# A change to a kernel

A Trainium2 kernel in raw Bass. Each change is traced through the code before it is run; then its result is given, and at the end why.

## The inputs

From the reference program:

~~~python
D_MODEL = 1024
BATCH = 1
SEQ = 512
DEPTH = 2
N_MEM = 256
N_HEADS = 4
HEAD_DIM = 64
BRANCH_W = N_HEADS * HEAD_DIM
N_BRANCH = 5
ROPE_THETA = 500000.0
ROT_64 = 16
ROT_32 = 8
Q_BLOCK = 128
IDX_HEADS = 8
IDX_DIM = 32
TOPK_MAX = 256
MOBA_BLOCK = 256
MOBA_TOPK = 3
MOBA_Q_CHUNK = 64
DIFF_DIM = 32
Q_LORA = 256
KV_LORA = 128
MLA_NOPE = 64
MLA_ROPE = 32
MLA_V = 64
DN_ALPHA = (2 * DEPTH) ** 0.25
DN_BETA = (8 * DEPTH) ** -0.25
LN_EPS = 1e-5
RMS_EPS = 1e-6
IN_LAYOUT = (
    ("a_q", BRANCH_W), ("a_k", BRANCH_W), ("a_v", BRANCH_W),
    ("i_q", IDX_HEADS * IDX_DIM), ("i_k", IDX_DIM), ("i_w", IDX_HEADS),
    ("b_q", BRANCH_W), ("b_k", BRANCH_W), ("b_v", BRANCH_W),
    ("c_q", BRANCH_W), ("c_k", BRANCH_W), ("c_v", BRANCH_W),
    ("d_cq", Q_LORA), ("d_ckv", KV_LORA), ("d_kr", MLA_ROPE),
    ("e_q", BRANCH_W),
    ("z", N_BRANCH * BRANCH_W),
    ("g", N_BRANCH * D_MODEL),
)
IN_WIDTH = sum(s for _, s in IN_LAYOUT)
def setup_inputs(seed: int = 0) -> dict:
    key = jax.random.key(seed)
    ks = jax.random.split(key, 16)
    f32 = jnp.float32
    def nrm(k, shape, scale):
        return jax.random.normal(k, shape, f32) * scale
    return {
        "x": nrm(ks[0], (BATCH, SEQ, D_MODEL), 1.0),
        "mem": nrm(ks[1], (BATCH, N_MEM, D_MODEL), 1.0),
        "ln0_g": 1.0 + nrm(ks[2], (D_MODEL,), 0.02),
        "ln0_b": nrm(ks[3], (D_MODEL,), 0.02),
        "w_in": nrm(ks[4], (DEPTH, D_MODEL, IN_WIDTH), D_MODEL ** -0.5),
        "mla_q_norm": 1.0 + nrm(ks[5], (DEPTH, Q_LORA), 0.02),
        "w_uq": nrm(ks[6], (DEPTH, Q_LORA, N_HEADS * (MLA_NOPE + MLA_ROPE)), Q_LORA ** -0.5),
        "mla_kv_norm": 1.0 + nrm(ks[7], (DEPTH, KV_LORA), 0.02),
        "w_ukv": nrm(ks[8], (DEPTH, KV_LORA, N_HEADS * (MLA_NOPE + MLA_V)), KV_LORA ** -0.5),
        "diff_lam": nrm(ks[9], (DEPTH, 4, DIFF_DIM), 0.1),
        "diff_norm": 1.0 + nrm(ks[10], (DEPTH, 2 * DIFF_DIM), 0.02),
        "w_mem_kv": nrm(ks[11], (DEPTH, D_MODEL, 2 * BRANCH_W), D_MODEL ** -0.5),
        "w_branch": nrm(ks[12], (DEPTH, N_BRANCH, BRANCH_W, D_MODEL), BRANCH_W ** -0.5 * DN_BETA),
        "w_out": nrm(ks[13], (DEPTH, D_MODEL, D_MODEL), D_MODEL ** -0.5 * DN_BETA),
        "ln_g": 1.0 + nrm(ks[14], (DEPTH, D_MODEL), 0.02),
        "ln_b": nrm(ks[15], (DEPTH, D_MODEL), 0.02),
    }
def setup_inputs(seed=0):
    import zlib
    import numpy as np
    out = dict(_drawn_inputs(seed))
    spreads = {}
    factors = {'mem': 7.104,
     'ln0_g': 2.775,
     'ln0_b': 2.668,
     'mla_q_norm': 8.0,
     'w_uq': 5.112,
     'mla_kv_norm': 8.0,
     'w_ukv': 3.924,
     'diff_lam': 8.0,
     'diff_norm': 8.0,
     'w_mem_kv': 6.735}
    for name, (base, spread) in spreads.items():
        noise = np.random.default_rng([zlib.crc32(name.encode()), seed]).standard_normal(out[name].shape)
        drawn = base * np.exp(spread * noise) if base else spread * noise
        out[name] = __import__('jax').numpy.asarray(drawn.astype(out[name].dtype))
    for name, factor in factors.items():
        out[name] = (out[name] * factor).astype(out[name].dtype)
    return out
~~~

## The kernel

This version passes the check below. Parts that the changes do not touch are left out, as marked.

~~~python
from contextlib import ExitStack
import numpy as np
import concourse.bass as bass
from concourse import mybir
F32 = mybir.dt.float32
F32R = mybir.dt.float32r
ALU = mybir.AluOpType
ACT = mybir.ActivationFunctionType
AX = mybir.AxisListType
P = 128
D = 1024
T = 512
DEPTH = 2
NT = T // P
KD = D // P
MEM = 256
NH = 4
HD = 64
BW = NH * HD
N_BRANCH = 5
IH, ID = 8, 32
TOPK = min(256, T // 4)
ROUNDS = TOPK // 8
QL, KVL = 256, 128
MR = 32
ROPE_THETA = 500000.0
ALPHA = (2 * DEPTH) ** 0.25
LN_EPS = 1e-5
RMS_EPS = 1e-6
MASKED = -1.0e30
TAKEN = -3.0e38
NAMES = [("a_q", BW), ("a_k", BW), ("a_v", BW), ("i_q", IH * ID), ("i_k", ID), ("i_w", IH),
         ("b_q", BW), ("b_k", BW), ("b_v", BW), ("c_q", BW), ("c_k", BW), ("c_v", BW),
         ("d_cq", QL), ("d_ckv", KVL), ("d_kr", MR), ("e_q", BW), ("z", N_BRANCH * BW), ("g", N_BRANCH * D)]
OFF = {}
# ... lines 36 to 39 left out
IN_WIDTH = _at
BRANCH = {b: i for i, b in enumerate("ABCDE")}
SCALE = {"A": HD ** -0.5, "B": HD ** -0.5, "C": (HD // 2) ** -0.5, "D": (HD + MR) ** -0.5, "E": HD ** -0.5}
UNITS = NT * NH
CHUNKS = {
# ... lines 45 to 54 left out
WIDTH = {c: sum(w for _, w in r) for c, r in CHUNKS.items()}
WIDTH["O0"] = WIDTH["O1"] = 512
WIDTH["DU"] = 640
ORDER = ["IX", "E", "A1", "A0", "B1", "B0", "gE0", "gE1", "gB0", "gB1", "C0", "C1", "gA0", "gA1",
         "D0", "D1", "DU", "gC0", "gC1", "gD0", "gD1", "O0", "O1"]
LAG_T, LAG_V = 2, 3
def prep_steps(b, j):
    if b == "D":
        return [("qt", b, j), ("ev", b, j)]
    return ([("qt", b, j // 2)] if j % 2 == 0 else []) + [("ev", b, j)]
def att_steps(b):
    out = [] if b == "E" else [[x] for j in range(2) for x in prep_steps(b, j)] + [[]]
    for i in range(UNITS + LAG_V):
        out.append([("V", b, i - LAG_V)] if i >= LAG_V else [])
        if 0 <= i - LAG_T < UNITS:
            out[-1].append(("T", b, i - LAG_T))
        out.append([("S", b, i)] if i < UNITS else [])
        if b != "E" and i in (4, 8):
            out[-1] += prep_steps(b, 1 + i // 4)
    return out
def diff_steps():
    out = [[("qt", "C", 0)], [("ev", "C", 0, 0)], [("ev", "C", 0, 1)], [], []]
    for i in range(UNITS + 3):
        first, second, third = [], [], []
        if 0 <= i - 3 < UNITS:
            first.append(("V", "C", i - 3))
        if 0 <= i - 2 < UNITS:
            first.append(("T", "C", i - 2))
        if i < UNITS:
            first.append(("S", "C", 2 * i))
            second.append(("S", "C", 2 * i + 1))
        if 0 <= i - 1 < UNITS:
            second.insert(0, ("W", i - 1))
        if i == 4:
            third.append(("qt", "C", 1))
        j, m = divmod(i + 3, 4)
        if j < NH and m < 2 and i < UNITS:
            third.append(("ev", "C", j, m))
        out += [first, second, third]
    return out
PLACES = [
    ("zero halves", ("A0", 3, 0), ("A0", 3, 0), 0.0),
    ("index transposes", ("E", 0, 2), ("E", 2, 1), 0.0),
    ("E queries", ("E", 3, 3), ("A1", 1, 2), 0.0),
    ("E attention", ("A1", 1, 2), ("B1", 1, 0), 0.0),
    ("index scores", ("E", 2, 2), ("A0", 2, 1), 0.0),
    ("top of tile 1", ("A1", 1, 1), ("A0", 2, 1), 0.0),
    ("top of tile 2", ("A0", 2, 2), ("B1", 3, 3), 0.0),
# ... lines 103 to 118 left out
def units(c):
    return 1 if c == "DU" else 4
WEIGHTS = [(c, u) for c in ORDER for u in range(units(c))]
def parts(c):
    return 5 if c[0] == "g" else 4
def size(c):
    return 10 * P if c[0] == "g" else 2 * WIDTH[c]
def plan():
# ... lines 127 to 134 left out
    at = {g: i for i, g in enumerate(groups)}
    extra = [[] for _ in groups]
    def spread(steps, first, last, bend=0.0):
        a, b = at[first], at[last]
        for i, s in enumerate(steps):
            x = i / len(steps)
            extra[a + int((b - a + 1) * ((1 - bend) * x + bend * x * x) + 1e-6)].extend(s)
# ... lines 142 to 145 left out
    extra[at[(ORDER[0], 1, 0)]] += [("xj", 2, 0), ("xj", 2, 1)]
    extra[at[(ORDER[0], 1, 1)]] += [("xj", 3, 0), ("xj", 3, 1)]
    def tiles(*kind):
        return [[kind + (t,)] for t in range(NT)]
    idx = [[("I", t, h)] for t in range(1, NT) for h in range(IH)]
    tops = [[[(kind, t, r)] for r in range(ROUNDS) for kind in ("top", "take")] for t in range(NT)]
    steps_of = {
        "index transposes": tiles("ixj"), "index scores": idx, "top of tile 1": tops[1],
        "top of tile 2": tops[2], "top of tile 3": tops[3] + [[("KB",)]], "zero halves": [[("kz",)]],
        "E queries": [[("qt", "E", 0)], [("ev", "E", 0)], [("ev", "E", 1)], [("qt", "E", 1)], [("ev", "E", 2)], [("ev", "E", 3)]],
        "E attention": att_steps("E"), "A attention": att_steps("A"), "B attention": att_steps("B"),
        "C attention": diff_steps(), "D attention": att_steps("D"),
        "D norms": tiles("rms"), "D latents": tiles("cj"),
        "roots and C norms": [[("R",)]] + [[("F", j)] for j in range(NH)],
        "norm gains": [[("prm",)]], "lambda": [[("lam",)]],
    }
    for b in "EBACD":
        steps_of[f"{b} out"] = [[("yj", b, k)] for k in range(2)]
    for name, first, last, bend in PLACES:
# ... lines 165 to 176 left out
PLAN = plan()
def loads():
    out = []
    for c in ORDER:
        if c == "gB1":
            out.append(("prm", 0))
        out += [(c, u) for u in range(units(c))]
    return out
LOADS = loads()
NRAW, NW = 3, 3
UNIT = 10 * P
PIECE = 320
assert len(LOADS) % NRAW == 0
C_ID, C_MASK = 0, P
C_ROPE = C_MASK + T
R64, R32, RM = 0, 32, 48
ROPE_W = 48 + 2 * MR
C_LAM = C_ROPE + NT * ROPE_W
C_EPS = C_LAM + 2 * DEPTH
C_RE = C_EPS + 2
C_N = C_RE + 1
# ... lines 198 to 219 left out
    def __init__(self, sem, known):
        self.sem, self.n, self.base, self.known = sem, 0, 0, known
    def step(self, key, by=1):
        self.n += by
        self.known.setdefault(key, self.n - self.base if key[0] != "first" else self.n)
        return by
    def layer(self, layer):
        if layer == 1:
            self.known.setdefault("per_layer", self.n - self.base)
        if layer == 0:
            self.known["ahead"] = self.n
        self.base = self.n
    def at(self, layer, key):
        if key[0] == "first":
            return self.known.get(key, 1)
        return self.known.get("ahead", 0) + layer * self.known.get("per_layer", 0) + self.known.get(key, 1)
def build(nc, known, x, mem, ln0_g, ln0_b, w_in, mla_q_norm, w_uq, mla_kv_norm, w_ukv, diff_lam,
          diff_norm, w_mem_kv, w_branch, w_out, ln_g, ln_b, consts, out):
    with ExitStack() as ctx:
        def sb(name, shape, dt=F32):
            return ctx.enter_context(nc.sbuf_tensor(name, shape, dt))
        def tally(name):
            return Tally(ctx.enter_context(nc.semaphore(name)), known.setdefault(name, {}))
        X = sb("residual", [P, NT, D])
        XTH = sb("stationary_head", [P, KD, T], F32R)
        XTL = sb("stationary_rest", [P, KD, T], F32R)
        M = sb("merged", [P, NT, D])
        MK_RAW = M[:].rearrange("p t d -> p (t d)").rearrange("p (s k n) -> p s k n", s=2, k=4)
        MT = M[:].rearrange("p t d -> p (t d)").rearrange("p (b n) -> p b n", b=KD)
        RAW = sb("raw_weights", [P, NRAW, UNIT])
        WH = sb("weights_head", [P, NW, UNIT], F32R)
        WL = sb("weights_rest", [P, NW, UNIT], F32R)
        ST0 = sb("staged_features", [P, NT, 512])
        ST1 = sb("staged_features_2", [P, NT, 512])
        MEMT = ST1[:].rearrange("p t n -> p (t n)").rearrange("p (k n) -> p k n", k=KD)
        VZ = sb("values_and_gates", [P, 2, NT, 512])
        KC = sb("mla_keys", [P, NT, NH, HD + MR])
        TL = sb("score_operands", [P, 9, T], F32R)
        KLZ = sb("key_rests", [P, 2, T], F32R)
        YTH = sb("branch_out_T_head", [P, 2, T], F32R)
        YTL = sb("branch_out_T_rest", [P, 2, T], F32R)
        IX_STAGE = M[:, :, 0:(IH + 1) * 3 * ID].rearrange("p t (h r c) -> p t h r c", h=IH + 1, r=3)
        IX_Q = [None, YTH, YTL, KLZ]
        IX_K = TL[:, 8, :]
        SM = sb("probabilities", [P, 2, T])
        PT = sb("probabilities_T", [P, T])
        TH = sb("activated", [P, 2, 512])
        SC_W = [0, 0, 2 * P, 5 * P]
        SC = sb("index_scores", [P, 9 * P])
        IW = sb("index_weights", [P, NT, IH])
        LN_IN = VZ[:, 0, :, :].rearrange("p t n -> p (t n)")
        MEM_IN = VZ[:, 1, :, :].rearrange("p t n -> p (t n)").rearrange("p (t d) -> p t d", t=2)
        MV = sb("memory_values", [P, 2, BW])
        PRM_N = QL + KVL + HD + 4 * ID
        PRM = sb("layer_norms", [P, PRM_N])
        CN = sb("consts_sb", [P, C_N])
        JNK = KC[:, 0].rearrange("p h c -> p (h c)")[:, 0:QL]
        DS = sb("vector_scratch", [P, 512])
        DF = sb("diff_out", [P, BW])
        MAPS = [SM[:, 0, :], SM[:, 1, :], SC[:, 0:T], SC[:, T:2 * T]]
        CF = sb("map_factors", [P, 4])
        NMX = sb("negated_maxima", [P, 4])
        RS = sb("row_sums", [P, 2, 8])
        RI = sb("reciprocals", [P, 8])
        DEV = sb("deviations", [P, NT])
        MS = sb("mla_norm_sums", [P, NT, 4])
        CS = sb("diff_norm_sums", [P, 2, NH, NT])
        BNS = sb("half_tile_stats", [P, NT, 12])
        BN = sb("norm_stats", [P, 16])
        LAM = sb("lambdas", [P, 8])
        DN = PRM[:, QL + KVL:QL + KVL + HD]
        TOP = sb("top_eight", [P, 8])
        SPILL = nc.dram_tensor("memory_T_kept", (P, KD * MEM), F32, kind="Internal").ap()
        G = [ctx.enter_context(nc.psum_tensor(f"product{i}", [P, 512], F32)) for i in range(NT)]
        U = ctx.enter_context(nc.psum_tensor("branch_product", [P, 512], F32))
        S = ctx.enter_context(nc.psum_tensor("scores", [P, 512], F32))
        TP = ctx.enter_context(nc.psum_tensor("transposed", [P, 512], F32))
        O = ctx.enter_context(nc.psum_tensor("context", [P, 512], F32))
# ... lines 298 to 327 left out
        used = tally("activated_used")
        gated = tally("gates_ready")
        roped = tally("rotated")
        final = tally("branch_tile_ready")
        rest = tally("rest_of_stationary")
        summed = tally("squares_summed")
        residual = tally("residual_added")
        v_chain = tally("vector_step")
        gained = tally("gain_applied")
        lo_done = tally("rest_split")
        normed = tally("normed")
        prm_copied = tally("norms_copied")
        def new_layer(mine, layer):
            for c in mine:
                c.layer(layer)
        ident = CN[:, C_ID:C_ID + P]
        def mask(w):
            return CN[:, C_MASK + T - w:C_MASK + T]
        def rope(t, off, half):
            at = C_ROPE + t * ROPE_W + off
            return CN[:, at:at + 2 * half], CN[:, at + 2 * half:at + 3 * half], CN[:, at + 3 * half:at + 4 * half]
        def raw_slot(item):
            return LOADS.index(item) % NRAW
        def w_slot(L, item):
            return (L * len(WEIGHTS) + WEIGHTS.index(item)) % NW
        def unread(engine, L, item):
# ... lines 354 to 363 left out
            else:
                engine.wait_ge(gemm.sem, gemm.at(Lo, (c, u, NT - 1)))
        def unit(b, u):
            j, t = divmod(u, NT)
            return t, j, MEM if b == "E" else (t + 1) * P
        def score_unit(b, u):
            return unit(b, u // 2 if b == "C" else u)
        def staged(b):
            return ST0 if b in "AD" else ST1
        def rows(j):
            r = HD * (j % 2)
            return slice(r, r + HD), slice(HD - r, 2 * HD - r)
        def probs(b, u):
            return MAPS[u % 4] if b == "C" else MAPS[u % 2]
        def y_bank(k):
            return ("TP", TP) if k == 0 else ("U", U)
        def l_bank(t):
            return ("TP", TP) if t % 2 == 0 else ("U", U)
        def prep_source(b, j):
            if b == "E":
                return TP, None, 0
            if b == "C":
                return G[2], G[3], HD * (j % 2)
            return G[2], G[3], 0 if b == "D" else HD * (j % 2)
        def vz(b):
            return 0 if b in "AC" else 1
        def before(key_step):
            same = [s for s in PLAN if s[0] == key_step[0]]
            i = same.index(key_step)
            return same[i - 1] if i else None
        block = ctx.enter_context(nc.Block())
        @block.sync
        def _(sp):
            def load_x(t):
                sp.dma_start(X[:, t, :], x[0, t * P:(t + 1) * P, :]).then_inc(x_in[t].sem, x_in[t].step(("first", t), 16))
            def load_mk(L, kh):
                sp.dma_start(MK_RAW[:, kh], w_mem_kv[L, kh * 512:(kh + 1) * 512, :].rearrange(
                    "(k p) n -> p k n", p=P)).then_inc(mk_in[kh].sem, mk_in[kh].step(("mk",), 16))
# ... lines 402 to 414 left out
            for L in range(DEPTH):
# ... lines 416 to 471 left out
                if L + 1 < DEPTH:
                    new_layer(mk_in, L + 1)
                    sp.wait_ge(rest.sem, rest.at(L, ("m", KD - 1)))
                    for kh in range(2):
                        load_mk(L + 1, kh)
            for t in range(NT):
                if t < NT - 1:
                    sp.wait_ge(normed.sem, normed.at(DEPTH - 1, ("t", t)))
                else:
                    sp.wait_ge(gained.sem, gained.at(DEPTH - 1, ("last",)))
# ... lines 482 to 484 left out
        def _(pool):
            def offset(L, t, key, b):
                pool.wait_ge(gained.sem, gained.at(L, key))
                nc.gpsimd.tensor_tensor(X[:, t, :], X[:, t, :], b, ALU.add).then_inc(normed.sem, normed.step(key))
            for t in range(NT - 1):
                offset(0, t, ("first", t), LN_IN[:, D:2 * D])
            for L in range(DEPTH):
                new_layer([lo_done, normed, prm_copied], L)
                for step in PLAN:
                    if step[0] == "l2" and step[1] < NT - 1:
                        offset(L, step[1], ("t", step[1]), LN_IN[:, D:2 * D])
                    if step[0] == "prm":
                        if L > 0:
                            pool.wait_ge(final.sem, final.at(L - 1, ("D", NH - 1)))
                        rw = raw[raw_slot(("prm", 0))]
                        pool.wait_ge(rw.sem, rw.at(L, ("prm", 0)))
                        nc.gpsimd.tensor_copy(PRM[:], RAW[:, raw_slot(("prm", 0)), 0:PRM_N]).then_inc(prm_copied.sem, prm_copied.step(("prm",)))
                    if step[0] == "split":
                        item = step[1:]
                        pool.wait_ge(head.sem, head.at(L, step))
                        sw, sr, n = w_slot(L, item), raw_slot(item), size(item[0])
                        for at in range(0, n, PIECE):
                            part = slice(at, min(at + PIECE, n))
                            ins = nc.gpsimd.tensor_tensor(WL[:, sw, part], RAW[:, sr, part], WH[:, sw, part].bitcast(F32),
                                                          ALU.subtract)
                        ins.then_inc(lo_done.sem, lo_done.step(item))
        @block.tensor
        def _(pe):
            freed = {}
            def claim(bank):
                if bank in freed:
                    c, L, key = freed.pop(bank)
                    pe.wait_ge(c.sem, c.at(L, key))
            def product3(dst, sh, sl, mh, ml, start, stop):
                nc.tensor.matmul(dst, sh, mh, start=start, stop=False)
                nc.tensor.matmul(dst, sh, ml, start=False, stop=False)
                return nc.tensor.matmul(dst, sl, mh, start=False, stop=stop)
# ... lines 522 to 531 left out
            for L in range(DEPTH):
                new_layer([gemm, u_done, s_done, t_done, v_done, m_done], L)
                for step in PLAN:
                    kind = step[0]
                    if kind == "grp":
# ... lines 537 to 540 left out
                        if c == "DU":
                            (na, a), (nb, b) = (("S", S), ("O", O)) if t % 2 == 0 else (("U", U), ("TP", TP))
                            claim(nb)
                            claim(na)
                            pe.wait_ge(rest.sem, rest.at(L, ("cj", t)))
                            n = slice(t * P, (t + 1) * P)
                            for k in range(2):
# ... lines 548 to 554 left out
                        if c[0] == "g":
# ... lines 556 to 565 left out
                            else:
                                claim("U")
                                if u == 0:
                                    pe.wait_ge(rest.sem, rest.at(L, ("y", c[1], 1)))
                                for k in range(2):
                                    last = product3(U[:], wh[:, 8 + k, :], wl[:, 8 + k, :], YTH[:, k, :], YTL[:, k, :],
# ... lines 572 to 577 left out
                        if c == ORDER[0] and u == 0:
                            pe.wait_ge(rest.sem, rest.at(L, ("x", t, 1)))
                        if c == "O0" and t == 0:
                            pe.wait_ge(rest.sem, rest.at(L, ("m", 2 * u + 1)))
                        wh, wl = (buf[:, sw, 0:2 * w].rearrange("p (k n) -> p k n", k=2) for buf in (WH, WL))
                        n = slice(t * P, (t + 1) * P)
# ... lines 584 to 620 left out
                    elif kind == "xj":
# ... lines 622 to 626 left out
                        elif L == 0:
                            pe.wait_ge(normed.sem, normed.at(0, ("first", t)))
                        elif t == NT - 1:
                            pe.wait_ge(gained.sem, gained.at(L - 1, ("last",)))
                        else:
                            pe.wait_ge(normed.sem, normed.at(L - 1, ("t", t)))
                        for i in range(4):
                            k = 4 * j + i
# ... lines 635 to 663 left out
                    elif kind == "cj":
                        t = step[1]
                        name, bank = l_bank(t)
                        claim(name)
                        pe.wait_ge(gated.sem, gated.at(L, ("D0", t)))
                        for i in range(3):
                            last = nc.tensor.transpose(bank[:, i * P:(i + 1) * P], ST0[:, t, i * P:(i + 1) * P], ident)
                        last.then_inc(t_done.sem, t_done.step(step))
                        freed[name] = (rest, L, step)
                    elif kind == "qt":
# ... lines 674 to 676 left out
                            pe.wait_ge(copied.sem, copied.at(L, ("E", NT - 1)))
                        elif b == "D":
                            pe.wait_ge(roped.sem, roped.at(L, ("dq", NT - 1)))
                        else:
                            pe.wait_ge(roped.sem, roped.at(L, (b + "0", NT - 1)))
                        name, bank = ("TP", TP) if b == "E" else ("G2", G[2])
                        claim(name)
                        src = VZ[:, 1] if b == "E" else staged(b)[:]
                        for t in range(NT):
                            last = nc.tensor.transpose(bank[0:w, t * P:(t + 1) * P], src[:, t, e * w:(e + 1) * w], ident)
                        last.then_inc(t_done.sem, t_done.step(("q", b, e)))
                        done = (rest, L, {"C": ("ev", b, 2 * e + 1, 1), "D": ("ev", b, e)}.get(b, ("ev", b, 2 * e + 1)))
                        freed[name] = done
                        if b != "E":
                            claim("G3")
                            for t in range(NT):
                                key = KC[:, t, e, :] if b == "D" else src[:, t, BW + e * P:BW + (e + 1) * P]
                                last = nc.tensor.transpose(G[3][0:w, t * P:(t + 1) * P], key, ident)
                            last.then_inc(t_done.sem, t_done.step(("k", b, e)))
                            freed["G3"] = done
                    elif kind == "I":
                        _, t, h = step
# ... lines 699 to 701 left out
                        w = (t + 1) * P
                        nc.tensor.matmul(U[:, 0:w], IX_Q[t][0:3 * ID, h // 4, (h % 4) * P:(h % 4 + 1) * P], IX_K[0:3 * ID, 0:w],
                                         start=True, stop=True).then_inc(s_done.sem, s_done.step(step))
                        freed["U"] = (act_out, L, step)
                    elif kind == "S":
                        _, b, u = step
                        t, j, w = score_unit(b, u)
                        claim("S")
                        if t == 0:
                            pe.wait_ge(rest.sem, rest.at(L, ("ev", b, j, 1) if b == "C" else ("ev", b, j)))
                            if b == "E" and u == 0:
                                pe.wait_ge(rest.sem, rest.at(L, ("ek", 1)))
                                pe.wait_ge(copied.sem, copied.at(L, ("mkv", 3)))
                        q = slice(t * P, (t + 1) * P)
                        if b == "C":
                            at = 4 * (j % 2) + 2 * (u % 2)
                            passes = [(TL[0:96, at, q], TL[0:96, at + 1, 0:w])]
                        elif b == "D":
                            qh, ql, kh, kl = (TL[0:HD + MR, 4 * (j % 2) + i] for i in range(4))
                            passes = [(qh[:, q], kh[:, 0:w]), (qh[:, q], kl[:, 0:w]), (ql[:, q], kh[:, 0:w])]
                        elif b == "E":
# ... lines 723 to 761 left out
        def _(act):
            th_n = [0]
            th_users = []
            def th_slot(L, key):
                n = th_n[0]
                if n >= 2:
                    Lo, ko = th_users[n - 2]
                    act.wait_ge(used.sem, used.at(Lo, ko))
                th_n[0] += 1
                th_users.append((L, key))
                return n % 2
            def copy(dst, src, scale=1.0):
                return nc.scalar.activation(dst, src, ACT.Copy, scale=scale)
            def chain(ins):
                ins.then_inc(a_chain.sem, a_chain.step(("n",)))
                act.wait_ge(a_chain.sem, a_chain.n)
            def normalize(L, t, key):
                act.wait_ge(summed.sem, summed.at(L, key + ("scale",)))
                nc.scalar.activation(X[:, t, :], X[:, t, :], ACT.Identity, bias=BN[:, 4 * t + 3:4 * t + 4],
                                     scale=BN[:, 4 * t + 2:4 * t + 3]).then_inc(scaled.sem, scaled.step(key))
# ... lines 782 to 792 left out
            for L in range(DEPTH):
                new_layer([head, act_out, copied, exped, moved, rooted, scaled, squared, a_chain], L)
                for step in PLAN:
# ... lines 796 to 805 left out
                    elif step == ("mkv", 1):
# ... lines 807 to 810 left out
                        for j in range(2):
                            copy(MV[:, j, :], (U, S)[j][:, 0:BW]).then_inc(copied.sem, copied.step(("mkv", 2 + j)))
                    elif kind == "mj":
                        b = step[1]
                        act.wait_ge(gemm.sem, gemm.at(L, ("gD1", 3, b // 2)))
                        act.wait_ge(used.sem, used.at(L, (f"gD{b // 4}", b % 4)))
                        copy(XTH[:, b, :], MT[:, b, :]).then_inc(moved.sem, moved.step(step))
                    elif kind == "xj":
# ... lines 819 to 838 left out
                    elif kind == "ev":
# ... lines 840 to 843 left out
                            act.wait_ge(s_done.sem, s_done.at(L, ("S", b, 8 * (j - 2) + 7 if b == "C" else 4 * (j - 2) + 3)))
# ... lines 845 to 854 left out
                        elif b == "D":
                            slot = 4 * (j % 2)
                            copy(TL[0:HD + MR, slot, :], qs[0:HD + MR, :]).then_inc(moved.sem, moved.step(("evq", b, j)))
                            act.wait_ge(t_done.sem, t_done.at(L, ("k", b, e)))
                            copy(TL[0:HD + MR, slot + 2, :], ks[0:HD + MR, :]).then_inc(moved.sem, moved.step(("evk", b, j)))
                        else:
                            r, o = rows(j)
                            copy(TL[r, 4 + j if b == "E" else 2 * (j % 2), :], qs[r, :]).then_inc(moved.sem, moved.step(("evq", b, j)))
# ... lines 863 to 878 left out
                                             scale=-1.0, accum_out=RS[:, j % 2, 2 * t + u % 2 if b == "C" else t:(2 * t + u % 2 if b == "C" else t) + 1]).then_inc(exped.sem, exped.step((b, u)))
# ... lines 880 to 887 left out
                    elif kind == "R":
                        act.wait_ge(squared.sem, squared.at(L, ("D0", NT - 1)))
                        nc.scalar.activation(MS[:, :, 2:4], MS[:, :, 0:2], ACT.Sqrt,
                                             bias=CN[:, C_RE:C_RE + 1]).then_inc(rooted.sem, rooted.step(("D0",)))
                        act.wait_ge(summed.sem, summed.at(L, ("Cn", NH - 1)))
                        nc.scalar.activation(CS[:, 1], CS[:, 0], ACT.Sqrt, scale=1.0 / HD,
                                             bias=CN[:, C_RE:C_RE + 1]).then_inc(rooted.sem, rooted.step(("C",)))
                    elif kind == "grp":
# ... lines 896 to 898 left out
                        if c == "DU":
# ... lines 900 to 903 left out
                            kv = b[:].rearrange("p (h c) -> p h c", h=NH)
                            copy(VZ[:, 1, t, 0:BW].rearrange("p (h c) -> p h c", h=NH), kv[:, :, HD:2 * HD], MS[:, t, 3:4]).then_inc(copied.sem, copied.step(("dv", t)))
                            copy(KC[:, t, :, 0:HD], kv[:, :, 0:HD], MS[:, t, 3:4]).then_inc(copied.sem, copied.step(("dk", t)))
                        elif c in ("A0", "B0", "C0"):
                            act.wait_ge(gemm.sem, gemm.at(L, (c, 3, t)))
# ... lines 909 to 915 left out
                        elif c in ("E", "A1", "B1", "C1", "D1"):
                            s = th_slot(L, (c, t))
                            act.wait_ge(gemm.sem, gemm.at(L, (c, 3, t)))
                            z0 = 0 if c == "D1" else BW
                            nc.scalar.activation(TH[:, s, 0:BW], G[t][:, z0:z0 + BW], ACT.Tanh, scale=0.5).then_inc(act_out.sem, act_out.step((c, t)))
                            if c != "D1":
                                copy(VZ[:, vz(c[0]), t, 0:BW], G[t][:, 0:BW]).then_inc(copied.sem, copied.step((c, t)))
                        elif c == "D0":
                            act.wait_ge(gemm.sem, gemm.at(L, (c, 3, t)))
# ... lines 925 to 941 left out
        def _(dve):
            th_n = [0]
            latest = []
            def note(tally, key):
                latest[:] = [tally, tally.n + 1]
                return tally.step(key)
            def settle():
                if latest:
                    dve.wait_ge(latest[0].sem, latest[1])
            def go(ins):
                ins.then_inc(v_chain.sem, v_chain.step(("n",)))
            def chain(ins):
                ins.then_inc(v_chain.sem, v_chain.step(("n",)))
                dve.wait_ge(v_chain.sem, v_chain.n)
            def rotate(xv, heads, half, t, off, ticks):
                cc, sn, sp_ = rope(t, off, half)
# ... lines 958 to 971 left out
            def half_stats(t, j):
                return nc.vector.bn_stats(BNS[:, t, 6 * j:6 * j + 6], X[:, t, j * 512:(j + 1) * 512])
            def stats(t, key):
                chain(half_stats(t, 1))
                nc.vector.bn_aggr(BN[:, 4 * t:4 * t + 2], BNS[:, t, :]).then_inc(summed.sem, note(summed, key))
            def scale(L, t, root_key, key):
                dve.wait_ge(rooted.sem, rooted.at(L, root_key))
                chain(nc.vector.reciprocal(BN[:, 4 * t + 2:4 * t + 3], DEV[:, t:t + 1]))
                nc.vector.scalar_tensor_tensor(out=BN[:, 4 * t + 3:4 * t + 4], in0=BN[:, 4 * t:4 * t + 1], scalar=-1.0,
                                               in1=BN[:, 4 * t + 2:4 * t + 3], op0=ALU.mult,
                                               op1=ALU.mult).then_inc(summed.sem, note(summed, key + ("scale",)))
            def gain(L, t, key, g):
                dve.wait_ge(scaled.sem, scaled.at(L, key))
                nc.vector.tensor_tensor(X[:, t, :], X[:, t, :], g, ALU.mult).then_inc(gained.sem, note(gained, key))
            dve.wait_ge(first_in.sem, first_in.at(0, ("first", "c")))
            for t in range(NT):
# ... lines 988 to 999 left out
            for L in range(DEPTH):
                new_layer([masked, joined, topped, inverted, used, gated, roped, final, rest, summed, residual, gained, v_chain], L)
                for step in PLAN:
                    kind = step[0]
                    if kind == "rms":
                        t = step[1]
                        dve.wait_ge(squared.sem, squared.at(L, ("D0", t)))
                        nc.vector.tensor_tensor(ST0[:, t, 0:QL + KVL], G[t][:, 0:QL + KVL], PRM[:, 0:QL + KVL],
                                                ALU.mult).then_inc(gated.sem, note(gated, ("D0", t)))
                        rotate(ST0[:, t, 384:416].rearrange("p (h c) -> p h c", h=1), 1, MR // 2, t, RM, ("kr", t))
                    elif kind == "l1":
# ... lines 1011 to 1017 left out
                    elif kind == "mj":
                        b = step[1]
                        dve.wait_ge(moved.sem, moved.at(L, step))
                        nc.vector.tensor_tensor(XTL[:, b, :], MT[:, b, :], XTH[:, b, :].bitcast(F32),
                                                ALU.subtract).then_inc(rest.sem, note(rest, ("m", b)))
                    elif kind == "xj":
                        _, t, j = step
# ... lines 1025 to 1027 left out
                        nc.vector.tensor_tensor(XTL[:, 4 * j:4 * j + 4, q], bank[:].rearrange("p (k n) -> p k n", k=4),
                                                XTH[:, 4 * j:4 * j + 4, q].bitcast(F32), ALU.subtract).then_inc(rest.sem, note(rest, ("x", t, j)))
                    elif kind == "yj":
                        _, b, k = step
                        dve.wait_ge(moved.sem, moved.at(L, step))
                        nc.vector.tensor_tensor(YTL[:, k, :], y_bank(k)[1][:], YTH[:, k, :].bitcast(F32),
                                                ALU.subtract).then_inc(rest.sem, note(rest, ("y", b, k)))
                    elif kind == "cj":
                        t = step[1]
                        n = slice(t * P, (t + 1) * P)
                        dve.wait_ge(moved.sem, moved.at(L, step))
                        nc.vector.tensor_tensor(TL[:, 3:6, n], l_bank(t)[1][:, 0:3 * P].rearrange("p (k n) -> p k n", k=3),
                                                TL[:, 0:3, n].bitcast(F32), ALU.subtract).then_inc(rest.sem, note(rest, step))
                    elif step == ("mkv", 1):
                        for j in range(NH):
                            r, o = rows(j)
                            go(nc.vector.memset(TL[o, j, MEM:2 * MEM].bitcast(F32), 0.0))
                        for j in range(NH):
# ... lines 1046 to 1049 left out
                                                          ALU.subtract)
                            if j % 2 == 0:
                                go(ins)
                            else:
                                ins.then_inc(rest.sem, note(rest, ("ek", j // 2)))
                    elif kind == "kz":
                        dve.wait_ge(s_done.sem, s_done.at(L, ("I", NT - 1, IH - 1)))
                        for j in range(2):
                            go(nc.vector.memset(KLZ[rows(j)[1], j, :].bitcast(F32), 0.0))
                    elif kind == "ev":
                        b, j = step[1:3]
                        qs, ks, at = prep_source(b, j)
                        if b == "C":
                            for m in step[3:]:
                                r = slice(at + 32 * m, at + 32 * m + 32)
                                slot = 4 * (j % 2) + 2 * m
                                dve.wait_ge(moved.sem, moved.at(L, ("evq", b, j, m)))
                                go(nc.vector.tensor_tensor(TL[32:64, slot, :], qs[r, :], TL[0:32, slot, :].bitcast(F32), ALU.subtract))
                                dve.wait_ge(moved.sem, moved.at(L, ("evk", b, j, m)))
# ... lines 1069 to 1076 left out
                        else:
# ... lines 1078 to 1081 left out
                            if b != "E":
                                go(ins)
                                dve.wait_ge(moved.sem, moved.at(L, ("evk", b, j)))
                                ins = nc.vector.tensor_tensor(KLZ[r, j % 2, :], ks[r, :], TL[r, slot + 1, :].bitcast(F32), ALU.subtract)
                        ins.then_inc(rest.sem, note(rest, step))
                    elif kind == "I":
                        _, t, h = step
# ... lines 1089 to 1092 left out
                        if h == 0:
                            nc.vector.tensor_scalar(dst, TH[:, s, 0:w], IW[:, t, h:h + 1], 0.0, ALU.mult, ALU.add).then_inc(used.sem, note(used, step))
                        else:
                            dve.wait_ge(used.sem, used.at(L, ("I", t, h - 1)))
                            nc.vector.scalar_tensor_tensor(out=dst, in0=TH[:, s, 0:w], scalar=IW[:, t, h:h + 1], in1=dst,
                                                           op0=ALU.mult, op1=ALU.add).then_inc(used.sem, note(used, step))
                        if h == IH - 1:
                            dve.wait_ge(used.sem, used.at(L, step))
                            chain(nc.vector.tensor_tensor(dst[:, t * P:w], dst[:, t * P:w], mask(P), ALU.add))
                    elif kind in ("top", "take"):
# ... lines 1103 to 1117 left out
                    elif kind == "S":
                        _, b, u = step
                        t, j, w = score_unit(b, u)
                        dve.wait_ge(s_done.sem, s_done.at(L, step))
                        if b == "A" and t > 0:
                            bias = SC[:, SC_W[t]:SC_W[t] + w]
                        elif b == "E":
                            bias = CN[:, C_MASK:C_MASK + w]
                        else:
                            bias = mask(w)
                        nc.vector.tensor_tensor_reduce(probs(b, u)[:, 0:w], S[:, 0:w], bias, -SCALE[b], -TAKEN, ALU.add, ALU.min,
                                                       NMX[:, u % 4:u % 4 + 1]).then_inc(masked.sem, note(masked, (b, u)))
                    elif kind == "V":
                        _, b, u = step
                        t, j, w = unit(b, u)
                        if t < NT - 1:
                            continue
                        z = VZ[:, vz(b), :, BW + j * HD:BW + (j + 1) * HD]
                        o = O[:, 0:BW].rearrange("p (t c) -> p t c", t=NT)
                        scratch = DS[:, 0:BW].rearrange("p (t c) -> p t c", t=NT)
                        dve.wait_ge(v_done.sem, v_done.at(L, (b, u)))
                        settle()
                        if b != "C":
                            dve.wait_ge(used.sem, used.at(L, (b + "1" if b != "E" else b, NT - 1)))
                            chain(nc.vector.reciprocal(RI[:, 0:4], RS[:, j % 2, 0:4]))
                            nc.vector.tensor_tensor(scratch, o, RI[:, 0:4].unsqueeze(2).to_broadcast([P, NT, HD]),
                                                    ALU.mult).then_inc(summed.sem, note(summed, (b, j)))
                            settle()
                            nc.vector.scalar_tensor_tensor(out=z, in0=scratch, scalar=0.5, in1=z, op0=ALU.mult,
                                                           op1=ALU.mult).then_inc(final.sem, note(final, (b, j)))
                        else:
                            first_sums = RS[:, j % 2, :].rearrange("p (t c) -> p t c", c=2)[:, :, 0]
                            d4 = DF[:].rearrange("p (t c) -> p t c", t=NT)
                            chain(nc.vector.reciprocal(RI[:, 0:4], first_sums))
                            nc.vector.tensor_tensor(d4, o, RI[:, 0:4].unsqueeze(2).to_broadcast([P, NT, HD]),
                                                    ALU.mult).then_inc(summed.sem, note(summed, ("C", j)))
                            dve.wait_ge(summed.sem, summed.at(L, ("C", j)))
                            go(nc.vector.tensor_tensor(scratch, d4, d4, ALU.mult))
                            chain(nc.vector.tensor_tensor(z, z, d4, ALU.mult))
                            nc.vector.tensor_tensor(z, z, DN.unsqueeze(1).to_broadcast([P, NT, HD]),
                                                    ALU.mult).then_inc(gated.sem, note(gated, ("Cz", j)))
                            nc.vector.tensor_reduce(CS[:, 0, j, :], scratch, AX.X, ALU.add).then_inc(summed.sem, note(summed, ("Cn", j)))
                    elif kind == "lam":
                        dve.wait_ge(prm_copied.sem, prm_copied.at(L, ("prm",)))
                        settle()
                        dl = PRM[:, QL + KVL + HD:].rearrange("p (a b d) -> p a b d", a=2, b=2)
                        chain(nc.vector.tensor_tensor(DS[:, 0:2 * ID].rearrange("p (a d) -> p a d", a=2),
                                                      dl[:, :, 0, :], dl[:, :, 1, :], ALU.mult))
                        nc.vector.tensor_reduce(LAM[:, 0:2], DS[:, 0:2 * ID].rearrange("p (a d) -> p a d", a=2), AX.X,
                                                ALU.add).then_inc(summed.sem, note(summed, ("lam",)))
                        dve.wait_ge(rooted.sem, rooted.at(L, ("lam",)))
                        chain(nc.vector.tensor_tensor(LAM[:, 5:6], LAM[:, 3:4], LAM[:, 2:3], ALU.subtract))
                        chain(nc.vector.tensor_tensor(LAM[:, 4:5], LAM[:, 5:6], CN[:, C_LAM + L:C_LAM + L + 1], ALU.add))
                        chain(nc.vector.tensor_scalar(DN, DN,
# ... lines 1172 to 1178 left out
                        dve.wait_ge(exped.sem, exped.at(L, ("C", 2 * i + 1)))
# ... lines 1180 to 1187 left out
                        dve.wait_ge(rooted.sem, rooted.at(L, ("C",)))
                        nc.vector.reciprocal(CS[:, 1], CS[:, 1]).then_inc(inverted.sem, note(inverted, ("C",)))
                    elif kind == "F":
                        j = step[1]
                        z = VZ[:, 0, :, BW + j * HD:BW + (j + 1) * HD]
                        dve.wait_ge(inverted.sem, inverted.at(L, ("C",)))
                        dve.wait_ge(gated.sem, gated.at(L, ("Cz", j)))
                        nc.vector.tensor_tensor(z, z, CS[:, 1, j, :].unsqueeze(2).to_broadcast([P, NT, HD]),
                                                ALU.mult).then_inc(final.sem, note(final, ("C", j)))
                    elif kind == "grp":
                        _, c, u, t = step
                        if u < 3 and c[0] != "g" and c != "DU":
                            continue
                        if c == "DU":
                            dve.wait_ge(copied.sem, copied.at(L, ("dk", t)))
                            nc.vector.tensor_copy(KC[:, t, :, HD:HD + MR],
                                                  ST0[:, t, 384:416].unsqueeze(1).to_broadcast([P, NH, MR])).then_inc(v_chain.sem, v_chain.step(("n",)))
                            rotate(ST0[:, t, 0:384].rearrange("p (h c) -> p h c", h=NH)[:, :, HD:HD + MR], NH, MR // 2, t, RM, ("dq", t))
                        elif c in ("A0", "B0"):
# ... lines 1207 to 1222 left out
                        elif c in ("E", "A1", "B1", "C1", "D1"):
# ... lines 1224 to 1229 left out
                            nc.vector.scalar_tensor_tensor(out=VZ[:, vz(c[0]), t, BW:2 * BW], in0=TH[:, s, 0:BW], scalar=1.0,
                                                           in1=G[t][:, z0:z0 + BW], op0=ALU.add,
                                                           op1=ALU.mult).then_inc(used.sem, note(used, (c, t)))
                        elif c[0] == "g":
                            if t != 4:
# ... lines 1235 to 1240 left out
                            if c[1] == "E":
                                nc.vector.scalar_tensor_tensor(out=m, in0=TH[:, s, :], scalar=1.0, in1=U[:], op0=ALU.add,
                                                               op1=ALU.mult).then_inc(used.sem, note(used, (c, u)))
                            else:
                                chain(nc.vector.scalar_tensor_tensor(out=TH[:, s, :], in0=TH[:, s, :], scalar=1.0, in1=U[:],
                                                                     op0=ALU.add, op1=ALU.mult))
                                nc.vector.tensor_tensor(m, m, TH[:, s, :], ALU.add).then_inc(used.sem, note(used, (c, u)))
                        elif c[0] == "O":
                            cc = int(c[1])
# ... lines 1250 to 1260 left out
_INS = ["x", "mem", "ln0_g", "ln0_b", "w_in", "mla_q_norm", "w_uq", "mla_kv_norm", "w_ukv", "diff_lam",
        "diff_norm", "w_mem_kv", "w_branch", "w_out", "ln_g", "ln_b"]
def kernel(**inputs):
# ... lines 1264 to 1270 left out
    for _ in range(2):
        nc = _bacc.Bacc("TRN2", target_bir_lowering=False, num_devices=1)
        args = [nc.dram_tensor(name, a.shape, _mybir.dt.from_np(a.dtype), kind="ExternalInput").ap()
                for name, a in arrays.items()]
        args.append(nc.dram_tensor("out_0_dram", (1, T, D), _mybir.dt.float32, kind="ExternalOutput").ap())
# ... lines 1276 to 1279 left out
~~~

## The check

Each version is built for the chip and then run in the instruction-level simulator with its race detector on. The run must end, and the outputs must be finite and agree with the reference within bounds. A version can fail by a data race, a semaphore race, a deadlock, NaN or inf, wrong values, a read of memory that it has not written, or a refusal by the build. The simulator fills memory that was never written with NaN and refuses most reads of bytes that still belong to an earlier tile.

## Change 1, to the kernel above

~~~diff
--- before.py
+++ after.py
@@ -63,7 +63,9 @@
         return [("qt", b, j), ("ev", b, j)]
     return ([("qt", b, j // 2)] if j % 2 == 0 else []) + [("ev", b, j)]
 def att_steps(b):
-    out = [] if b == "E" else [[x] for j in range(2) for x in prep_steps(b, j)] + [[]]
+    out = [] if b == "E" else [[("qt", b, 0)]] + [[x, ("er",) + x[1:]] for j in range(2) for x in prep_steps(b, j) if x[0] == "ev"] + [[]]
+    if b == "D":
+        out = [[("qt", b, 0)], [("ev", b, 0)], [("er", b, 0), ("qt", b, 1)], [("ev", b, 1)], [("er", b, 1)], []]
     for i in range(UNITS + LAG_V):
         out.append([("V", b, i - LAG_V)] if i >= LAG_V else [])
         if 0 <= i - LAG_T < UNITS:
@@ -71,9 +73,14 @@
         out.append([("S", b, i)] if i < UNITS else [])
         if b != "E" and i in (4, 8):
             out[-1] += prep_steps(b, 1 + i // 4)
+        if b != "E" and i in (5, 9):
+            out[-2].append(("er", b, 1 + i // 4))
+        if i >= LAG_V and (i - LAG_V) % NT == NT - 1:
+            out[-1].append(("fin", b, (i - LAG_V) // NT))
     return out
 def diff_steps():
-    out = [[("qt", "C", 0)], [("ev", "C", 0, 0)], [("ev", "C", 0, 1)], [], []]
+    out = [[("qt", "C", 0)], [("ev", "C", 0, 0)], [("er", "C", 0, 0), ("ev", "C", 0, 1)], [("er", "C", 0, 1)], []]
+    late = []
     for i in range(UNITS + 3):
         first, second, third = [], [], []
         if 0 <= i - 3 < UNITS:
@@ -85,11 +92,16 @@
             second.append(("S", "C", 2 * i + 1))
         if 0 <= i - 1 < UNITS:
             second.insert(0, ("W", i - 1))
+        second += late
+        late = []
+        if i >= 3 and (i - 3) % NT == NT - 1:
+            third.append(("fin", "C", (i - 3) // NT))
         if i == 4:
             third.append(("qt", "C", 1))
         j, m = divmod(i + 3, 4)
         if j < NH and m < 2 and i < UNITS:
             third.append(("ev", "C", j, m))
+            late = [("er", "C", j, m)]
         out += [first, second, third]
     return out
 PLACES = [
@@ -152,7 +164,7 @@
     steps_of = {
         "index transposes": tiles("ixj"), "index scores": idx, "top of tile 1": tops[1],
         "top of tile 2": tops[2], "top of tile 3": tops[3] + [[("KB",)]], "zero halves": [[("kz",)]],
-        "E queries": [[("qt", "E", 0)], [("ev", "E", 0)], [("ev", "E", 1)], [("qt", "E", 1)], [("ev", "E", 2)], [("ev", "E", 3)]],
+        "E queries": [[("qt", "E", 0)], [("ev", "E", 0), ("ev", "E", 1)], [("er", "E", 0), ("er", "E", 1)], [("qt", "E", 1)], [("ev", "E", 2), ("ev", "E", 3)], [("er", "E", 2), ("er", "E", 3)]],
         "E attention": att_steps("E"), "A attention": att_steps("A"), "B attention": att_steps("B"),
         "C attention": diff_steps(), "D attention": att_steps("D"),
         "D norms": tiles("rms"), "D latents": tiles("cj"),
@@ -499,6 +511,12 @@
                         rw = raw[raw_slot(("prm", 0))]
                         pool.wait_ge(rw.sem, rw.at(L, ("prm", 0)))
                         nc.gpsimd.tensor_copy(PRM[:], RAW[:, raw_slot(("prm", 0)), 0:PRM_N]).then_inc(prm_copied.sem, prm_copied.step(("prm",)))
+                    if step[:3] == ("grp", "C1", 3):
+                        t = step[3]
+                        pool.wait_ge(used.sem, used.at(L, ("C1", t)))
+                        z = VZ[:, 0, t, BW:2 * BW].rearrange("p (h c) -> p h c", h=NH)
+                        nc.gpsimd.tensor_tensor(z, z, DN.unsqueeze(1).to_broadcast([P, NH, HD]),
+                                                ALU.mult).then_inc(normed.sem, normed.step(("zn", t)))
                     if step[0] == "split":
                         item = step[1:]
                         pool.wait_ge(head.sem, head.at(L, step))
@@ -685,7 +703,7 @@
                         for t in range(NT):
                             last = nc.tensor.transpose(bank[0:w, t * P:(t + 1) * P], src[:, t, e * w:(e + 1) * w], ident)
                         last.then_inc(t_done.sem, t_done.step(("q", b, e)))
-                        done = (rest, L, {"C": ("ev", b, 2 * e + 1, 1), "D": ("ev", b, e)}.get(b, ("ev", b, 2 * e + 1)))
+                        done = (rest, L, {"C": ("er", b, 2 * e + 1, 1), "D": ("er", b, e)}.get(b, ("er", b, 2 * e + 1)))
                         freed[name] = done
                         if b != "E":
                             claim("G3")
@@ -708,7 +726,7 @@
                         t, j, w = score_unit(b, u)
                         claim("S")
                         if t == 0:
-                            pe.wait_ge(rest.sem, rest.at(L, ("ev", b, j, 1) if b == "C" else ("ev", b, j)))
+                            pe.wait_ge(rest.sem, rest.at(L, ("er", b, j, 1) if b == "C" else ("er", b, j)))
                             if b == "E" and u == 0:
                                 pe.wait_ge(rest.sem, rest.at(L, ("ek", 1)))
                                 pe.wait_ge(copied.sem, copied.at(L, ("mkv", 3)))
@@ -1056,7 +1074,7 @@
                         dve.wait_ge(s_done.sem, s_done.at(L, ("I", NT - 1, IH - 1)))
                         for j in range(2):
                             go(nc.vector.memset(KLZ[rows(j)[1], j, :].bitcast(F32), 0.0))
-                    elif kind == "ev":
+                    elif kind == "er":
                         b, j = step[1:3]
                         qs, ks, at = prep_source(b, j)
                         if b == "C":
@@ -1127,11 +1145,9 @@
                             bias = mask(w)
                         nc.vector.tensor_tensor_reduce(probs(b, u)[:, 0:w], S[:, 0:w], bias, -SCALE[b], -TAKEN, ALU.add, ALU.min,
                                                        NMX[:, u % 4:u % 4 + 1]).then_inc(masked.sem, note(masked, (b, u)))
-                    elif kind == "V":
-                        _, b, u = step
-                        t, j, w = unit(b, u)
-                        if t < NT - 1:
-                            continue
+                    elif kind == "fin":
+                        _, b, j = step
+                        u = NT * j + NT - 1
                         z = VZ[:, vz(b), :, BW + j * HD:BW + (j + 1) * HD]
                         o = O[:, 0:BW].rearrange("p (t c) -> p t c", t=NT)
                         scratch = DS[:, 0:BW].rearrange("p (t c) -> p t c", t=NT)
@@ -1153,9 +1169,8 @@
                                                     ALU.mult).then_inc(summed.sem, note(summed, ("C", j)))
                             dve.wait_ge(summed.sem, summed.at(L, ("C", j)))
                             go(nc.vector.tensor_tensor(scratch, d4, d4, ALU.mult))
-                            chain(nc.vector.tensor_tensor(z, z, d4, ALU.mult))
-                            nc.vector.tensor_tensor(z, z, DN.unsqueeze(1).to_broadcast([P, NT, HD]),
-                                                    ALU.mult).then_inc(gated.sem, note(gated, ("Cz", j)))
+                            dve.wait_ge(normed.sem, normed.at(L, ("zn", NT - 1)))
+                            nc.vector.tensor_tensor(z, z, d4, ALU.mult).then_inc(gated.sem, note(gated, ("Cz", j)))
                             nc.vector.tensor_reduce(CS[:, 0, j, :], scratch, AX.X, ALU.add).then_inc(summed.sem, note(summed, ("Cn", j)))
                     elif kind == "lam":
                         dve.wait_ge(prm_copied.sem, prm_copied.at(L, ("prm",)))
~~~

### Trace

1. Hunks, in order.
 - `att_steps`: the opening list now has `er` steps, D has its own list, `er` follows at i = 5 and 9, and `("fin", b, j)` is appended.
 - `diff_steps`: `er` steps run late and `fin` sits in `third`.
 - "E queries": `ev` pairs, then `er` pairs.
 - Pool: at `("grp","C1",3,t)`, VZ[:,0,t,256:512] is multiplied by DN, with increment `normed` key `("zn", t)`.
 - PE: the bank-free keys of G2, G3 and TP, and the S wait, move from `ev` to `er` on `rest`.
 - DVE: the subtract block is now `er`; the V block is now `fin`.
 - DVE, C part: the DN multiply is removed along with a `chain`, and a wait on `normed` is added. It touches DS, DF, VZ, CS, and semaphores v_chain, gated, summed.

2. Does every `ev` on ACT have one `er` on DVE, placed before its consumer? For A: `[qt0] [ev0,er0] [ev1,er1] []`. At i=4 `prep_steps("A",2)` adds qt1 and ev2, and at i=5 `out[-2]` receives `er` 1+5//4=2. At i=8 ev3 is added, and at i=9 er3. S for head 2 starts at i=8 and for head 3 at i=12. The PE waits `("er", b, j)` at t==0, so both are in time. Each key is the tuple that DVE posts through `note(rest, step)`. The names match.

3. Can the G2/G3 claims lock up? In A, qt1 at i=4 waits er1, which is in the opening list. In D the list reads `[qt0] [ev0] [er0, qt1] [ev1] [er1] []`: qt1 waits er0, earlier in the same list. At i=4 qt2 waits er1, and at i=8 qt3 waits er2, placed at i=5. Each wait points backwards in the plan, so no cycle arises here.

4. C indices: i=1 gives `divmod(4,4)` = (1,0), with ev in the third list and er in the second list of i=2. i=2 gives (1,1), with er at i=3. S for head 1 starts in the first list of i=4. qt(C,1), at i=4 third, waits `("er","C",1,1)` from i=3. i=5, 6 give head 2 with er at 6, 7, before i=8. i=9, 10 give head 3 with er at 10, 11, before i=12. The opening list covers head 0. `for m in step[3:]` gets exactly one m. All eight pairs are made once.

5. "E queries": qt0, both ev, both er, qt1, both ev, both er. The range E(3,3) to A1(1,2) has 8 groups and 6 steps, giving offsets 0,1,2,4,5,6. er 1 lands at offset 2, before qt1 at offset 4, whose TP claim waits it. er 3 lands at offset 6, A1(1,1), ahead of E attention at A1(1,2). Closed by that arithmetic.

6. Does delaying the O read let PE overwrite O or ACT overwrite RS? Unit 3 has V at i=6, and fin(0) follows S(6) in the plan. V(4) is at i=7. The free key of O is left out, but `summed` and `final` are still stepped under `(b, j)`, and `("C", j)` likewise. For RS, head 2 uses RS[:,0] from u=8; its exp must follow the masked S(8), which DVE issues after fin(0). The reciprocal of fin(0) is followed by a `chain` wait, so RS is read by then. In C, head 2's first score is in i=8, after fin at i=6. The last fin is at i=18 in both lists, (18-3)//4 = 3. RS is safe.

7. Does the move of fin past its old step put it after `yj`? A, B and C lists keep their lengths; D grows by one (43 to 44). The place lines for these are left out, so the order against `yj` is not settled here.

8. The Pool multiply: operands VZ and DN are both SBUF, which is legal for that engine. z is [128,4,64] and the broadcast DN is [128,4,64]. It waits `used` at ("C1", t), the DVE write of exactly those columns. DN is scaled in `lam` on DVE; whether `lam` precedes C1 in the plan is in the left-out places, so that is open. New `normed` steps repeat once per layer, so `per_layer` stays uniform, and the waits by key for ("t", t) take the new count.

9. Does the DVE side see the Pool product? `dve.wait_ge(normed.sem, normed.at(L, ("zn", NT - 1)))` waits the fourth piece. All eight Pool cores must finish for each completion, and waiting t=3 also requires the count of t=0..2. z is therefore ordered before `nc.vector.tensor_tensor(z, z, d4, ALU.mult)`. For d4, the wait on `summed` at ("C", j) is kept. F still waits `gated` at ("Cz", j), which is the new z product. z and d4 are covered.

10. Which waits left with the removed `chain`? Old sequence: `go(scratch = d4*d4)` raised v_chain to n; `chain(z*d4)` raised it to n+1 and waited n+1. That wait also covered the scratch write, because both increments are on v_chain. Then came z*DN and `tensor_reduce(CS[:,0,j,:], scratch, ...)`.
 New sequence for j=0: wait `summed` ("C",0); scratch write to DS[:,0:256], v_chain n, no wait; wait `normed`; z multiply, gated increment, no wait; `tensor_reduce` reading DS[:,0:256].

11. Does any wait between write and read cover v_chain n? `go` is only `ins.then_inc(v_chain.sem, ...)`. The `normed` wait concerns Pool work done at C1, unrelated to this write. `note` records the tally but does not wait; `settle()` is not called between. So nothing orders the DS write before the DS read except queue position with one instruction between them.

12. Is queue position enough? The Trainium skill's VectorE page says the DRAIN does not make a same-engine read-after-write safe and that the vendor's compiler wants a semaphore for it. The same page reports that one intervening DVE op removed the staleness in a measurement, so silicon might read right values here. That is timing and not an ordering by semaphore. Elsewhere this kernel waits for DVE's own results even at long distance, for example `used` at (b+"1", NT-1) before reading z in `fin`. For j=1..3 and both layers the sequence is the same.

13. Other neighbours: the non-C path keeps `chain`, `settle`, and the `used` wait, so scratch is settled before its reader. For C the `settle()` at the top covers older readers of DS and DF.

14. Weighing: the unordered scratch write and `tensor_reduce` read are in printed lines and occur in the first C `fin` on every schedule. The open points (the place of `lam`, and of `yj` after D) are only possible. Values would probably be right, since execution is in order. The forecast is that the race detector reports DS, written by the square and read by the reduce with no wait between.

Verdict before the run: it fails with a data race (chance of passing: 14 in 100).

### Result

The version failed with a data race.

~~~text
RaceCondition: Single-core race (core 0)
READ(vector_scratch) without proper synchronization with prior op WRITE(vector_scratch) which is DVE instruction #527, but this READ is only synchronized with DVE instructions through #526.
Prior Instruction I-12841 : DVE TensorTensor wait:S[squares_summed]>=22 out=[dt.float32@vector_scratch_set:[[512, 128], [1, 256]]] in=[dt.float32@diff_out_set:[[256, 128], [1, 256]], dt.float32@diff_out_set:[[256, 128], [1, 256]]] op=AluOpType.mult  update:S[vector_step]++1
Current Instruction I-12844 : DVE TensorReduce out=[dt.float32@diff_norm_sums_set:[[32, 128], [1, 4]]] in=[dt.float32@vector_scratch_set:[[512, 128], [64, 4], [1, 64]]] op=AluOpType.add axis=AxisListType.X  update:S[squares_summed]++1
~~~

## Trying a fix

Steps 10 to 12 found this fault: prior I-12841, DVE #527, is the square into `scratch` that raises `vector_step`; I-12844 is the reduce, synchronized only through #526. The reduce needs a wait or an explicit drain that covers the square; `chain` supplies such a wait and keeps the gain on Pool.

~~~diff
--- before.py
+++ after.py
@@ -1169,5 +1169,5 @@
                                                     ALU.mult).then_inc(summed.sem, note(summed, ("C", j)))
                             dve.wait_ge(summed.sem, summed.at(L, ("C", j)))
-                            go(nc.vector.tensor_tensor(scratch, d4, d4, ALU.mult))
+                            chain(nc.vector.tensor_tensor(scratch, d4, d4, ALU.mult))
                             dve.wait_ge(normed.sem, normed.at(L, ("zn", NT - 1)))
                             nc.vector.tensor_tensor(z, z, d4, ALU.mult).then_inc(gated.sem, note(gated, ("Cz", j)))
~~~

`chain` posts the same single `vector_step` count as `go` and then waits for it, so the reduce is ordered after the square for every head and layer, and no later count shifts. The z product is still read behind `gated`. No space changes. The risk is a fault hidden until now: the left-out places may put D's last `fin` too late for its `yj`. The pass through C's Pool product makes a misplaced `lam` unlikely. Chance of passing: 83 in 100.

The patched version passed the check.

The run confirms that the ordered pair was the only fault the check met; the patched version was not run on a chip. The patch cures it: the reduce now follows a wait that counts the square. The multiplication by `DN` stays on Pool. The z product is now also held behind the square, which the pair does not need; the same wait just before `tensor_reduce` would order the pair without that. The forecast's doubt about D's `yj` rested on left-out places.

## Why change 1 failed

The rule is that on VectorE queue position does not order a same-engine read after a write; it comes from the message and from the Trainium skill's VectorE page.

Before the change, the `chain` on the z product protected the pair: it waited for the newest `v_chain` value, which counts the square too.

Harm on a chip is unclear: that page reports stale reads without a semaphore, but also that one intervening DVE op removed them, and here the z product intervenes. It states that as a measurement on particular pairs, not as a guarantee.

The trace in hindsight. The verdict before the run was right. Steps 10 and 11 decided it, and they hold.

Step 5 leans on the left-out group order. Steps 7 and 8 left open the place of `yj` after D and of `lam` before C1. The patched version keeps both and passes, which settles them for the simulator only. In step 14, "Values would probably be right" is a guess that no run shows, and its reason, "since execution is in order", does not hold: the page cited in step 12 measured stale reads between DVE instructions issued in order.

To carry over. When a change removes a wait for an instruction's completion, such as a `chain`, list every earlier result that the wait also covered, and find what now orders each of them before its readers.
